# A change to a kernel

A Trainium2 kernel in raw Bass. Each change is traced through the code before it is run; then its result is given, and at the end why.

## The inputs

From the reference program:

~~~python
D_MODEL = 1024
BATCH = 1
SEQ = 512
DEPTH = 1
HEAD_DIM = 64
ATTN_SCALE = HEAD_DIM ** -0.5
QBLK = 128
A_HEADS = 8
A_LATENT = 128
IDX_HEADS = 8
IDX_DIM = 64
IDX_SCALE = (IDX_HEADS * IDX_DIM) ** -0.5
TOPK_MAX = 256
B_HEADS = 4
C_GROUPS = ((128, 1), (512, 4), (2048, 16))
C_HEADS_PER_GROUP = 4
C_HEADS = C_HEADS_PER_GROUP * len(C_GROUPS)
N_BUCKETS = 32
MAX_DISTANCE = 2048
N_BIAS_HEADS = A_HEADS + B_HEADS + C_HEADS
D_FF = -(-8 * D_MODEL // (3 * 256)) * 256
N_BRANCH = 3
IN_SPLITS = (A_HEADS * HEAD_DIM, A_LATENT, IDX_HEADS * IDX_DIM, IDX_DIM, IDX_HEADS,
             B_HEADS * 2 * HEAD_DIM, B_HEADS * 2 * HEAD_DIM, B_HEADS * 2 * HEAD_DIM,
             C_HEADS * HEAD_DIM, C_HEADS * HEAD_DIM, C_HEADS * HEAD_DIM,
             D_MODEL, D_MODEL, D_MODEL)
IN_WIDTH = sum(IN_SPLITS)
EPS = 1e-6
kernel_name = 'hybrid_dsa_diff_dilated_gated_block'
_drawn_inputs = setup_inputs
def setup_inputs(seed: int = 0) -> dict:
    key = jax.random.key(seed)
    ks = jax.random.split(key, 24)
    f32 = jnp.float32
    nrm = lambda k, shape, s: jax.random.normal(k, shape, f32) * s
    gain = lambda k, shape: 1.0 + 0.02 * jax.random.normal(k, shape, f32)
    L, D = DEPTH, D_MODEL
    return {
        'x': nrm(ks[0], (BATCH, SEQ, D), 1.0),
        'c': nrm(ks[1], (BATCH, D), 1.0),
        'w_ada': nrm(ks[2], (L, D, 6 * D), D ** -0.5),
        'b_ada': nrm(ks[3], (L, 6 * D), 0.02),
        'g_norm1': gain(ks[4], (L, D)),
        'w_in': nrm(ks[5], (L, D, IN_WIDTH), D ** -0.5),
        'w_uk': nrm(ks[6], (L, A_HEADS, HEAD_DIM, A_LATENT), HEAD_DIM ** -0.5),
        'w_uv': nrm(ks[7], (L, A_HEADS, A_LATENT, HEAD_DIM), A_LATENT ** -0.5),
        'g_kv': gain(ks[8], (L, A_LATENT)),
        'lam_q1': nrm(ks[9], (L, HEAD_DIM), 0.1),
        'lam_k1': nrm(ks[10], (L, HEAD_DIM), 0.1),
        'lam_q2': nrm(ks[11], (L, HEAD_DIM), 0.1),
        'lam_k2': nrm(ks[12], (L, HEAD_DIM), 0.1),
        'g_subln': gain(ks[13], (L, 2 * HEAD_DIM)),
        'w_branch_a': nrm(ks[14], (L, A_HEADS * HEAD_DIM, D), (A_HEADS * HEAD_DIM) ** -0.5),
        'w_branch_b': nrm(ks[15], (L, B_HEADS * 2 * HEAD_DIM, D), (B_HEADS * 2 * HEAD_DIM) ** -0.5),
        'w_branch_c': nrm(ks[16], (L, C_HEADS_PER_GROUP * HEAD_DIM, D), (C_HEADS_PER_GROUP * HEAD_DIM) ** -0.5),
        'w_out': nrm(ks[17], (L, D, D), D ** -0.5),
        'g_norm2': gain(ks[18], (L, D)),
        'w_gate_up': nrm(ks[19], (L, D, 2 * D_FF), D ** -0.5),
        'w_down': nrm(ks[20], (L, D_FF, D), D_FF ** -0.5),
        'rel_bias': nrm(ks[21], (N_BUCKETS, N_BIAS_HEADS), 0.5),
        'g_final': gain(ks[22], (D,)),
    }
def setup_inputs(seed=0):
    import zlib
    import numpy as np
    out = dict(_drawn_inputs(seed))
    spreads = {}
    factors = {'g_norm1': 4.097,
     'g_kv': 8.0,
     'lam_q1': 22.987,
     'lam_k1': 34.566,
     'lam_k2': 40.128,
     'g_subln': 28.778,
     'g_norm2': 4.641,
     'g_final': 8.138,
     'lam_q2': 8.0}
    for name, (base, spread) in spreads.items():
        noise = np.random.default_rng([zlib.crc32(name.encode()), seed]).standard_normal(out[name].shape)
        drawn = base * np.exp(spread * noise) if base else spread * noise
        out[name] = __import__('jax').numpy.asarray(drawn.astype(out[name].dtype))
    for name, factor in factors.items():
        out[name] = (out[name] * factor).astype(out[name].dtype)
    return out
~~~

## The kernel

This version passes the check below. Parts that the changes do not touch are left out, as marked.

~~~python
from contextlib import ExitStack
import concourse.bass as bass
from concourse import mybir
F32 = mybir.dt.float32
F32R = mybir.dt.float32r
ALU = mybir.AluOpType
ACT = mybir.ActivationFunctionType
P = 128
D = 1024
S = 512
KT = D // P
NBLK = S // P
DH = 64
A_H, B_H, C_H = 8, 4, 4
DFF = 2816
FT = DFF // P
CW = 256
TOPK = 128
EPS = 1e-6
ATTN_SCALE = DH ** -0.5
IDX_SCALE = (8 * 64) ** -0.5
LAM_INIT = 0.8 - 0.6
BIG = 1e30
UNSEEN = -3.0e38
TAKEN = -3.4e38
COL_AQ, COL_AKV, COL_IQ, COL_IKW = 0, 512, 640, 1152
COL_BQ, COL_BK, COL_BV = 1224, 1736, 2248
COL_CQ, COL_CK, COL_CV = 2760, 3528, 4296
COL_Z = 5064
W_AB, W_C0, W_C1 = 640, 384, 256
FL_AB = 0
# ... lines 32 to 34 left out
FL_W = FL_C2 + 4 * W_C1
ROW_AB, ROW_C0, ROW_C1, ROW_C2, ROW_W = 0, 640, 1024, 1280, 1536
CH_A, CH_CQK, CH_CV, CH_BQK, CH_BV, CH_Z, CH_OUT, CH_GU, CH_DN, CH_END = 0, 6, 12, 14, 18, 20, 40, 44, 66, 78
TL_A, TL_CQK, TL_CV, TL_ATT = 0, 14, 26, 30
MIX_C1, MIX_A, MIX_B, N_MIX = 16, 32, 64, 80
N_STEP = 88
STEP_OC = 49
Z_STEPS = (66, 69, 72, 76, 80, 84)
NL_RING, NLB_RING = 4, 7
def transposed_upto(v):
    return min(v - 3 if v < MIX_B else v - 2, N_MIX - 1)
def multiplied_upto(v):
    return min((v - 3 if v < MIX_B else v - 2) - 1, N_MIX - 1)
def transposes_at(v):
    return range(max(transposed_upto(v - 1) + 1, 0), transposed_upto(v) + 1)
def products_at(v):
    return range(max(multiplied_upto(v - 1) + 1, 0), multiplied_upto(v) + 1)
def subs_of(v):
    return [v] if v < MIX_B else [MIX_B + 2 * (v - MIX_B), MIX_B + 2 * (v - MIX_B) + 1]
def mix_of(k):
    return k if k < MIX_B else MIX_B + (k - MIX_B) // 2
def blk_of(v):
    return v // 4 if v < MIX_A else v % 4
def width_of(v):
    if v < MIX_C1:
        return P if v < 4 else 2 * P
    if v < MIX_A:
        return 2 * P
    return P * (v % 4 + 1)
def index_steps(t):
    return range(4 * (t - 7), 4 * (t - 7) + 4) if t < 10 else range(12 + 3 * (t - 10), 15 + 3 * (t - 10))
def qlat_at(v):
    return (v - 30) // 4 if 30 <= v < 62 and (v - 30) % 4 == 0 else None
def uv_after(p):
    return (p - 36) // 4 if 36 <= p <= 64 and p % 4 == 0 else None
def ob_at(v):
    return (v - 73) // 4 if 73 <= v <= 85 and (v - 73) % 4 == 0 else None
def dense_at(v):
    if v < MIX_A:
        return ("bqk", v // 4), range(2 * (v % 4), 2 * (v % 4) + 2)
    n, part = divmod(v - MIX_A - 2, 4)
    if 0 <= n < 8 and part < 3:
        return ("bv", n), (range(0, 3), range(3, 6), range(6, 8))[part]
    for n, v0 in enumerate(Z_STEPS):
        if v0 <= v < v0 + 3:
            return ("z", n), (range(0, 3), range(3, 6), range(6, 8))[v - v0]
    return None
def dense_ending_at(v):
    d = dense_at(v)
    return d[0] if d is not None and KT - 1 in d[1] else None
def chunk_starting_at(v):
    return {0: 14, 8: 15, 16: 16, 24: 17, MIX_A + 2: 18, MIX_A + 18: 19, Z_STEPS[0]: 20, Z_STEPS[2]: 21,
            Z_STEPS[4]: 22}.get(v)
def attention_tiles():
    names = []
    for v in range(N_STEP):
        if qlat_at(v) is not None:
            names.append(("qlat", qlat_at(v)))
        if dense_at(v) is not None and 0 in dense_at(v)[1]:
            names.append(dense_at(v)[0])
        for p in products_at(v):
            if uv_after(p) is not None:
                names.append(("uv", uv_after(p)))
        if v == STEP_OC:
            names += [("oc", 0), ("oc", 1)]
        if ob_at(v) is not None:
            names.append(("ob", ob_at(v)))
    return {n: TL_ATT + t for t, n in enumerate(names)}
ATT_TILE = attention_tiles()
TL_Z = TL_ATT + len(ATT_TILE)
TL_OUT = TL_Z + 42
def tile_z(g):
    return TL_Z + 6 + 12 * (g - 1) if g else TL_Z
def chunk_z(g):
    return CH_Z + 5 * g
TL_GU = TL_OUT + 8
TL_DN = TL_GU + 44
assert TL_Z % 2 == 0
def use(n, i=0, per=0):
    assert per % 2 == 0
    return n % 2, n // 2 + (per // 2) * i
def hybrid_block(nc, a, out):
    ctx = ExitStack()
    def place(name, at_kb, shape, dt=F32):
        return nc.alloc_sbuf_tensor_at(name, shape, dt, offset=16512 + int(at_kb * 1024))
    def sem(name):
        return ctx.enter_context(nc.semaphore(name))
    with ctx:
# ... lines 123 to 131 left out
        R = 84.5
# ... lines 133 to 143 left out
        ada1_sum = [place(f"ada1_sum{g}", R + 103 + 4 * g, [P, D]) for g in range(2)]
        aq_T = place("aq_T", R + 0, [P, 4, S])
        kv_T = place("kv_T", R + 8, [P, S])
        kv_nat = place("kv_nat", R + 10, [P, NBLK, P])
        score = place("score", R + 12, [P, 1152])
# ... lines 149 to 156 left out
        cv = place("cv", R + 57, [P, NBLK, 3 * CW])
        bqk = place("bqk", R + 69, [P, 8, S])
        bv = place("bv", R + 85, [P, NBLK, 2 * CW])
        nl = [place(f"nl{b}", R + 17 + 2 * b, [P, S]) for b in range(NL_RING)]
        w_uk = place("w_uk_sb", R + 25, [P, 4, P])
# ... lines 162 to 165 left out
        oa_lo = place("oa_lo", R + 41, [P, 4, S], F32R)
        ob_hi = place("ob_hi", R + 49, [P, 4, S], F32R)
        ob_lo = place("ob_lo", R + 57, [P, 4, S], F32R)
        oc_hi = place("oc_hi", R + 93, [P, 2, S], F32R)
        oc_lo = place("oc_lo", R + 97, [P, 2, S], F32R)
        o_near = place("o_near", R + 101, [P, NBLK, CW])
        o_far = place("o_far", R + 105, [P, NBLK, CW + 8])
        tab = [place(f"tab{b}", R + 109.25 + 2 * b, [P, S]) for b in range(2)]
        tab_near = place("tab_near", R + 109.25, [P, C_H, 2 * P])
        tab_far = place("tab_far", R + 113.25, [P, C_H, 2 * P])
        tm = [place(f"tm{b}", R + 113.25 + 2 * b, [P, S]) for b in range(2)]
        qlat = [place(f"qlat{b}", R + 117.25 + 2 * b, [P, S]) for b in range(2)]
        nlb = [place(f"nlb{b}", R + 113.25 + 2 * b, [P, S]) for b in range(3)]
        w_uv = place("w_uv_sb", R + 121.25, [P, A_H, DH])
        mg_lo = place("mg_lo", R + 0, [P, KT, S], F32R)
        z0 = place("z0", R + 0, [P, 6, S])
        ada3 = place("ada3", 0, [P, KT, D])
        ada3_sum = place("ada3_sum", R + 21, [P, D])
        sig_a = place("sig_a", R + 17, [P, 2, S])
        sig_b = place("sig_b", R + 21, [P, 2, S])
        mg = place("mg", R + 25, [P, 2, S])
        gate_t = place("gate_t", R + 29, [P, 2, S])
        ada2_sum = place("ada2_sum", R + 101, [P, D])
        ada2 = [place(f"ada2_{b}", R + 105 + 8 * b, [P, 2, D]) for b in range(2)]
        mg_hi = place("mg_hi", R + 69, [P, KT, S], F32R)
# ... lines 191 to 207 left out
        def col(n):
            taken[0] += n
            assert taken[0] <= 768
            return cst[:, taken[0] - n:taken[0]]
# ... lines 212 to 224 left out
        def bank(name):
            return ctx.enter_context(nc.psum_tensor(name, [P, S], F32))
# ... lines 227 to 231 left out
        row_dram = nc.dram_tensor("row_flat", [1, FL_W], F32, kind="Internal").ap()
        rep_dram = nc.dram_tensor("row_copies", [P, FL_W], F32, kind="Internal").ap()
        far_dram = nc.dram_tensor("far_rows", [S, CW + 8], F32, kind="Internal").ap()
# ... lines 235 to 341 left out
        def wait_tile_made(eng, t, i=0, per=0):
            b, k = use(t, i, per)
            eng.wait_ge(tile_made[b], k + 1)
        def out_bank(b, half_):
            return [[s_ps[0], s_ps[1], o_ps[0], o_ps[1]], [t_ps[1], tile_ps[0], tile_ps[1], s_ps[0]]][half_][b]
        def xt_bank(kt):
            return [s_ps[0], s_ps[1], t_ps[0], t_ps[1]][kt % 4]
        def wait_tile_out(eng, t):
            b, k = use(t)
            eng.wait_ge(tile_out[b], k + 1)
        def nl_of(k):
            if k < MIX_B:
                return nl[k % NL_RING], (k - NL_RING if k >= NL_RING else None)
            j = k - MIX_B
            b = (nlb + nl)[j % NLB_RING]
            if j < 3:
                return b, None
            return b, (MIX_B - 7 + j if j < 7 else mix_of(k - NLB_RING))
        def table_of(v):
            w = width_of(v)
            if v < MIX_C1:
                return tab_near[:, v % 4, 2 * P - w:2 * P]
            if v < MIX_A:
                return tab_far[:, v % 4, :]
            return tab[(v // 4) % 2][:, S - w:S]
        w_in = a["w_in"][0]
        def cols(c0, n):
            return w_in[:, c0:c0 + n].rearrange("(k p) n -> p k n", p=P)
# ... lines 370 to 372 left out
            def load(n, parts):
                s, k = use(n)
                if k:
                    sp.wait_ge(w_split[s], k)
                for kt, c0, src in parts:
                    sp.dma_start(w_raw[s][:, 0:kt, c0:c0 + src.shape[2]], src).then_inc(w_loaded[s], 16)
                    n_loaded[s] += 1
# ... lines 380 to 410 left out
            def branch_cols(name, g):
                return a[name][0][:, g * CW:(g + 1) * CW].rearrange("(k p) n -> p k n", p=P)
            def toeplitz(f0, pitch, n_rows, w):
                dims = [[FL_W - 1, P]] + ([[pitch, n_rows]] if n_rows > 1 else []) + [[1, w]]
                return bass.AP(tensor=rep_dram.tensor, offset=f0 + P - 1, ap=dims)
# ... lines 416 to 450 left out
            def load_ada2(n, j):
                if j < 2:
                    sp.wait_ge(mod_made, n + 2)
                else:
                    sp.wait_ge(ada2_added, 8 * n + 2 * (j - 1))
                sp.dma_start(ada2[j % 2][:], a["w_ada"][0][2 * j * P:2 * (j + 1) * P, (n + 2) * D:(n + 3) * D]
                             .rearrange("(k p) n -> p k n", p=P)).then_inc(ada2_in[j % 2], 16)
# ... lines 458 to 471 left out
            def load_main(n, src):
                s, k = use(n)
                sp.wait_ge(w_split[s], k)
                sp.dma_start(w_raw[s][:, 0:src.shape[0] // P, :], src.rearrange("(k p) n -> p k n", p=P)) \
                    .then_inc(w_loaded[s], 16)
# ... lines 477 to 519 left out
            def power(n, dst, src, w):
                pool.wait_ge(pow_in, n)
                pool.tensor_tensor(dst, src, half[:, 0:w], ALU.pow).then_inc(pow_out, 1)
# ... lines 523 to 533 left out
            def mask_table(v):
                h, i = divmod(v - MIX_A, 4)
                if i == 0:
                    return
                w = width_of(v)
                off = P * i * (i + 1) // 2 - P
                pool.wait_ge(tab_in[h % 2], 16 * (h // 2 + 1))
                pool.wait_ge(mask_ready, 1)
                pool.wait_ge(shifted, max(v - 1, MIX_A))
                pool.tensor_tensor(tm[v % 2][:, 0:w], table_of(v), score[:, off:off + w], ALU.add) \
                    .then_inc(masked, 1)
# ... lines 545 to 560 left out
            def add_squares(m, total, src, made):
                pool.wait_ge(made, m + 1)
                n = 2 + 2 * (total + m)
                if m:
                    pool.tensor_tensor(sq_t[:], src, src, ALU.mult).then_inc(pool_seq, 1)
                    pool.wait_ge(pool_seq, n + 1)
                    pool.tensor_tensor(sq_acc[:], sq_acc[:], sq_t[:], ALU.add).then_inc(pool_seq, 1)
                else:
                    pool.tensor_tensor(sq_acc[:], src, src, ALU.mult).then_inc(pool_seq, 2)
                pool.wait_ge(pool_seq, n + 2)
# ... lines 571 to 585 left out
        def _(pe):
            def chunk_ready(n, i=0, per=0):
                s, k = use(n, i, per)
                pe.wait_ge(w_split[s], k + 1)
                return s
            def tile_start(t, i=0, per=0):
                b, k = use(t, i, per)
                if t >= 2:
                    pe.wait_ge(tile_out[b], k)
                return b
            def project(s, t, x_hi, x_lo, kts, m0, mw=P, i=0, per=0, first=True, last=True, ready=None):
                b = tile_start(t, i, per) if first else use(t, i, per)[0]
                for n, (kw, kx) in enumerate(kts):
# ... lines 599 to 609 left out
            def project_two(n, t, i=0, per=0, tper=0, mw=(P, P), x=(h_hi, h_lo), kts=straight, ready=None):
                s = chunk_ready(n, i, per)
                for m in range(2):
                    project(s, t + m, *x, kts, m * P, mw[m], i, tper, ready=None if m else ready)
            def mod_columns(sums, n, m0, i=0):
                for m in range(n):
                    mm = pe.matmul(mod_ps[:, bass.ds(m0 + m + 8 * i, 1)], sums[:, m * P:(m + 1) * P], ones[:, 0:1],
                                   start=True, stop=True)
                mm.then_inc(mod_made, 1)
# ... lines 619 to 622 left out
            for j in range(3):
                pe.matmul([t_ps[0], t_ps[1], s_ps[1]][j][0:24, :], relb[:, :], onehot[:, j * S:(j + 1) * S],
                          start=True, stop=True).then_inc(pe0, 1)
            pe.wait_ge(x_scaled, NBLK)
            pe.wait_ge(brow_out, 3)
# ... lines 628 to 639 left out
            def index_scores(n):
                h, i = n // 3, n % 3 + 1
                if n >= 4:
                    pe.wait_ge(idx_relu, n - 3)
                ps = [s_ps[0], s_ps[1], t_ps[0], t_ps[1]][n % 4]
                pe.matmul(ps[:, 0:P * (i + 1)], iq_split[:, h, i * P:(i + 1) * P],
                          ik_hi[:, 0:P * (i + 1)], start=True, stop=False)
                pe.matmul(ps[:, 0:P * (i + 1)], iq_split[:, h, i * P:(i + 1) * P],
                          ik_lo[:, 0:P * (i + 1)], start=False, stop=True).then_inc(idx_made, 1)
            s = chunk_ready(3)
            project(s, 6, h_hi, h_lo, straight, 0)
# ... lines 651 to 683 left out
            def turn_values(m):
                wait_tile_out(pe, TL_CV + m)
                if m >= 2:
                    pe.wait_ge(cv_copied, m - 1)
                for r in range(NBLK):
                    mm = pe.transpose(t_ps[m % 2][:, r * P:(r + 1) * P], pt[m % 2][:, r * P:(r + 1) * P], ident[:])
                mm.then_inc(cv_turned, 1)
# ... lines 691 to 699 left out
            def near(t, h):
                return cqk[DH * (h % 2):DH * (h % 2) + DH, t + h // 2, :]
            def scores(k):
                v = mix_of(k)
                w, i = width_of(v), blk_of(v)
                if k >= 2:
                    pe.wait_ge(shifted, k - 1)
                ps = s_ps[k % 2]
                if v < MIX_C1:
                    h = v % 4
                    mm = pe.matmul(ps[:, 0:w], near(0, h)[:, i * P:(i + 1) * P],
                                   near(6, h)[:, (i + 1) * P - w:(i + 1) * P], start=True, stop=True)
                elif v < MIX_A:
                    h, r = v % 4, (v - MIX_C1) // 4
                    for g in range(2):
                        mm = pe.matmul(ps[:, g * P:(g + 1) * P], near(2 + 2 * g, h)[:, r * P:(r + 1) * P],
                                       near(8 + 2 * g, h)[:, r * P:(r + 1) * P], start=True, stop=True)
                elif v < MIX_B:
                    h = (v - MIX_A) // 4
                    if i == 0:
                        wait_tile_out(pe, ATT_TILE["qlat", h])
                    mm = pe.matmul(ps[:, 0:w], qlat[h % 2][:, i * P:(i + 1) * P], kv_T[:, 0:w], start=True, stop=True)
                else:
                    h, m = (v - MIX_B) // 4, k % 2
                    mm = pe.matmul(ps[:, 0:w], bqk[DH * m:DH * m + DH, h, i * P:(i + 1) * P],
                                   bqk[DH * m:DH * m + DH, 4 + h, 0:w], start=True, stop=True)
                mm.then_inc(scores_made, 1)
            def transpose_probs(v):
                if v < MIX_A:
                    pe.wait_ge(exped, v + 1)
                elif v < MIX_B:
                    pe.wait_ge(normed, v - MIX_A + 1)
                else:
                    pe.wait_ge(mixed, v - MIX_B + 1)
# ... lines 734 to 739 left out
            def times_values(v):
                if v == MIX_B:
                    wait_tile_out(pe, ATT_TILE["bv", 6])
                    wait_tile_out(pe, ATT_TILE["bv", 7])
                pe.wait_ge(pt_ready, v + 1)
                g = v // 4
                if v % 4 == 0 and g >= 2:
                    if v < MIX_A + 8:
                        pe.wait_ge(o_read[g % 2], g // 2)
                    elif v < MIX_B + 8:
                        pe.wait_ge(olat_in, g - 2 - MIX_A // 4 + 1)
                    else:
                        pe.wait_ge(ob_scaled, g - 2 - MIX_B // 4 + 1)
                o, p_t, nj = o_ps[g % 2], pt[v % 2], width_of(v) // P
                for j in range(nj):
                    p_j, flags = p_t[:, j * P:(j + 1) * P], dict(start=j == 0, stop=j == nj - 1)
                    if v < MIX_C1:
                        h, i = v % 4, v // 4
                        mm = pe.matmul(o[:, h * DH:(h + 1) * DH], p_j, cv[:, i + 1 - nj + j, h * DH:(h + 1) * DH],
                                       **flags)
                    elif v < MIX_A:
                        h, r = v % 4, (v - MIX_C1) // 4
                        c0 = CW * (1 + j) + h * DH
                        mm = pe.matmul(o[:, h * DH:(h + 1) * DH], p_j, cv[:, r, c0:c0 + DH], **flags)
                    elif v < MIX_B:
                        i = v % 4
                        mm = pe.matmul(o[:, i * P:(i + 1) * P], kv_nat[:, j, :], p_j, **flags)
                    else:
                        h, i = (v - MIX_B) // 4, v % 4
                        mm = pe.matmul(o[:, i * P:(i + 1) * P], p_j, bv[:, j, h * P:(h + 1) * P], **flags)
                if v % 4 == 3:
                    mm.then_inc(o_made[g % 2], 1)
                else:
                    mm.then_inc(pt_used, 1)
            def latent_queries(h):
                b = tile_start(ATT_TILE["qlat", h])
                if h == 0:
                    pe.wait_ge(wu_in, 32)
                d0 = DH * (h % 2)
                pe.matmul(tile_ps[b][:], w_uk[d0:d0 + DH, h // 2, :], aq_T[d0:d0 + DH, h // 2, :],
                          start=True, stop=True).then_inc(tile_made[b], 1)
            def up_values(h):
                b = tile_start(ATT_TILE["uv", h])
                pe.wait_ge(olat_in, h + 1)
                pe.matmul(tile_ps[b][0:DH, :], w_uv[:, h, :], olat[:], start=True, stop=True) \
                    .then_inc(tile_made[b], 1)
            def transpose_c(t):
                b = tile_start(ATT_TILE["oc", t])
                pe.wait_ge(oc_mixed, NBLK)
                for r in range(NBLK):
                    mm = pe.transpose(tile_ps[b][:, r * P:(r + 1) * P], o_near[:, r, t * P:(t + 1) * P], ident[:])
                mm.then_inc(tile_made[b], 1)
            def transpose_b(h):
                b = tile_start(ATT_TILE["ob", h])
                pe.wait_ge(ob_scaled, h + 1)
                for r in range(NBLK):
                    mm = pe.transpose(tile_ps[b][:, r * P:(r + 1) * P], olat[:, r * P:(r + 1) * P], ident[:])
                mm.then_inc(tile_made[b], 1)
            def project_z(v):
                if chunk_starting_at(v) is not None:
                    chunk_ready(chunk_starting_at(v))
                (_, n), kts = dense_at(v)
                project((CH_Z + n // 2) % 2, ATT_TILE["z", n], h_hi, h_lo, [(k, k) for k in kts], n % 2 * P,
                        first=0 in kts, last=KT - 1 in kts)
            def project_b(v):
                if chunk_starting_at(v) is not None:
                    chunk_ready(chunk_starting_at(v))
                (kind, n), kts = dense_at(v)
                t = ATT_TILE[kind, n]
                if kind == "bqk":
                    project((CH_BQK + n // 2) % 2, t, h_hi, h_lo, [(k, k) for k in kts], n % 2 * P,
                            first=0 in kts, last=KT - 1 in kts)
                    return
                s, r = (CH_BV + n // 4) % 2, n % 4
                b = tile_start(t) if 0 in kts else t % 2
                for kt in kts:
                    hh, hl = h_hi[:, kt, r * P:(r + 1) * P], h_lo[:, kt, r * P:(r + 1) * P]
                    pe.matmul(tile_ps[b][:, 0:CW], hh, w_hi[s][:, kt, :], start=kt == 0, stop=False)
                    pe.matmul(tile_ps[b][:, 0:CW], hh, w_lo[s][:, kt, :], start=False, stop=False)
                    mm = pe.matmul(tile_ps[b][:, 0:CW], hl, w_hi[s][:, kt, :], start=False, stop=kt == KT - 1)
                if KT - 1 in kts:
                    mm.then_inc(tile_made[b], 1)
            pe.wait_ge(idx_relu, 24)
            pe.wait_ge(kv_ready, 1)
            for v in range(N_STEP):
                if qlat_at(v) is not None:
                    latent_queries(qlat_at(v))
                if v == MIX_B:
                    wait_tile_out(pe, ATT_TILE["bqk", 6])
                    wait_tile_out(pe, ATT_TILE["bqk", 7])
                if v < MIX_A:
                    if v % 2 == 0:
                        scores(v)
                        scores(v + 1)
                elif v < N_MIX:
                    for k in subs_of(v):
                        scores(k)
                if dense_at(v) is not None:
                    if dense_at(v)[0][0] == "z":
                        project_z(v)
# ... lines 840 to 847 left out
                for p in products_at(v):
                    times_values(p)
                    if uv_after(p) is not None:
                        up_values(uv_after(p))
                if v == STEP_OC:
                    transpose_c(0)
                    transpose_c(1)
                if ob_at(v) is not None:
                    transpose_b(ob_at(v))
            four, of_c = straight[0:4], [(4, 0), (5, 1)]
            project_two(chunk_z(0) + 3, TL_Z + 0, x=(oa_hi, oa_lo), kts=four)
            wait_tile_out(pe, ATT_TILE["ob", 2])
            wait_tile_out(pe, ATT_TILE["ob", 3])
            project_two(chunk_z(0) + 4, TL_Z + 2, x=(ob_hi, ob_lo), kts=four)
            project_two(chunk_z(0) + 4, TL_Z + 4, x=(oc_hi, oc_lo), kts=of_c)
            for g in range(1, 4):
                ch, tl = chunk_z(g), tile_z(g)
                project_two(ch + 0, tl + 0)
                project_two(ch + 1, tl + 2, x=(oa_hi, oa_lo), kts=four)
# ... lines 867 to 883 left out
            def sum_squares(n):
                pe.wait_ge(squared, n)
                for r in range(NBLK):
                    pe.matmul(t_ps[0][:, 8 * r:8 * r + 1], sq_acc[:, r * P:(r + 1) * P], ones[:, 0:1],
                              start=r == 0, stop=False)
                pe.wait_ge(last_sq, n)
                for r in range(NBLK):
                    mm = pe.matmul(t_ps[0][:, 8 * r:8 * r + 1], sq_last[:, r * P:(r + 1) * P], ones[:, 0:1],
                                   start=False, stop=r == NBLK - 1)
                mm.then_inc(ssq_made, 1)
# ... lines 894 to 913 left out
            def untranspose(half_):
                for b in range(NBLK):
                    if half_ == 1 and b == NBLK - 1:
                        pe.wait_ge(o_done[0], 1)
                    for j in range(4):
                        mm = pe.transpose(out_bank(b, half_)[:, j * P:(j + 1) * P],
                                          x2g[:, 4 * half_ + j, b * P:(b + 1) * P], ident[:])
                    mm.then_inc(ot_made[half_], 1)
# ... lines 922 to 927 left out
        def _(act):
            def make_hi(n, t_before, i=0, per=0, tper=0, used=None, kt=KT):
                s, k = use(n, i, per)
                act.wait_ge(w_loaded[s], (k + 1) * 16 + (16 if s == 0 and n >= 2 else 0))
                if used is not None:
                    act.wait_ge(dn_used, used)
                elif t_before is not None:
                    wait_tile_made(act, t_before, i, tper)
                nc.scalar.activation(w_hi[s][:, 0:kt, :], w_raw[s][:, 0:kt, :], ACT.Copy).then_inc(w_hi_made[s], 1)
            def evacuate(t, dst, scale=1.0, i=0, per=0, width=S, parts=P):
                wait_tile_made(act, t, i, per)
                b = t % 2
                nc.scalar.activation(dst, tile_ps[b][0:parts, 0:width], ACT.Copy, scale=scale) \
                    .then_inc(tile_out[b], 1)
# ... lines 942 to 953 left out
            for j, ps in enumerate((t_ps[0], t_ps[1], s_ps[1])):
                act.wait_ge(pe0, j + 2)
                act.activation(brow[:, j * S:(j + 1) * S], ps[0:24, :], ACT.Copy).then_inc(brow_out, 1)
            for kt in range(KT):
                act.wait_ge(xt_made, kt + 1)
# ... lines 959 to 966 left out
            def query_hi(t):
                wait_tile_made(act, t)
                act.activation(iq_split[0:DH, 2 * t, :], tile_ps[t % 2][0:DH, :], ACT.Copy)
                act.activation(iq_split[DH:P, 2 * t + 1, :], tile_ps[t % 2][DH:P, :], ACT.Copy).then_inc(iq_hi_made, 1)
# ... lines 971 to 982 left out
            def index_relu(n):
                w = P * (n % 3 + 2)
                act.wait_ge(idx_made, n + 1)
                if n >= 4:
                    act.wait_ge(idx_added, n - 3)
                act.activation(relu_t[n % 4][:, 0:w], [s_ps[0], s_ps[1], t_ps[0], t_ps[1]][n % 4][:, 0:w], ACT.Relu) \
                    .then_inc(idx_relu, 1)
# ... lines 990 to 1009 left out
            def evacuate_residues(t, dst, scale=1.0):
                wait_tile_made(act, t)
                nc.scalar.activation(dst.rearrange("p (r t) -> p r t", r=4),
                                     tile_ps[t % 2][:].rearrange("p (t r) -> p r t", r=4), ACT.Copy, scale=scale) \
                    .then_inc(tile_out[t % 2], 1)
            for i in range(3):
                for j, scale in enumerate((-ATTN_SCALE, 1.0)):
                    make_hi(CH_CQK + 2 * i + j + 1, TL_CQK + 4 * i + 2 * j - 1)
                    for m in range(2):
                        t, dst = TL_CQK + 4 * i + 2 * j + m, cqk[:, 2 * i + 6 * j + m, :]
                        if i == 0:
                            evacuate(t, dst, scale)
                        else:
                            evacuate_residues(t, dst, scale)
            def copy_turned(m):
                act.wait_ge(cv_turned, m + 1)
                act.activation(cv[:, :, CW + m * P:CW + (m + 1) * P],
                               t_ps[m % 2][:].rearrange("p (r c) -> p r c", r=4), ACT.Copy).then_inc(cv_copied, 1)
# ... lines 1028 to 1038 left out
            def exponentials(k):
                act.wait_ge(shifted, k + 1)
                b = nl_of(k)[0][:, 0:width_of(mix_of(k))]
                act.activation(b, b, ACT.Exp, bias=negmax[:, k:k + 1], scale=-1.0,
                               accum_out=expsum[:, k:k + 1]).then_inc(exped, 1)
            def copy_transposed(v):
                w = width_of(v)
                act.wait_ge(transposed, v + 1)
                if v >= 2:
                    u = v - 2
                    if u % 4 == 3:
                        act.wait_ge(o_made[u // 4 % 2], u // 4 // 2 + 1)
                    else:
                        act.wait_ge(pt_used, u + 1 - (u + 1) // 4)
                act.activation(pt[v % 2][:, 0:w], t_ps[v % 2][:, 0:w], ACT.Copy).then_inc(pt_ready, 1)
            def split_hi(name, dst, parts=P, scale=1.0):
                t = ATT_TILE[name]
                wait_tile_made(act, t)
                act.activation(dst, tile_ps[t % 2][0:parts, :], ACT.Copy, scale=scale).then_inc(att_hi, 1)
            for v in range(N_STEP):
                if v and dense_ending_at(v - 1) is not None:
                    kind, n = dense_ending_at(v - 1)
                    if kind == "z":
                        evacuate(ATT_TILE["z", n], z0[:, n, :])
                    elif kind == "bqk":
                        evacuate(ATT_TILE["bqk", n], bqk[:, n // 2 // 2 * 2 + n // 2 % 2 * 4 + n % 2, :],
                                 1.0 if n // 2 % 2 else -ATTN_SCALE)
                    else:
                        evacuate(ATT_TILE["bv", n], bv[:, n % 4, n // 4 * CW:(n // 4 + 1) * CW], width=CW)
                for p in products_at(v - 1):
                    if uv_after(p) is not None:
                        h = uv_after(p)
                        d0 = DH * (h % 2)
                        split_hi(("uv", h), oa_hi[d0:d0 + DH, h // 2, :], DH)
                if v < N_MIX:
                    for k in subs_of(v):
                        exponentials(k)
                if v == 0:
                    copy_turned(3)
                if v and chunk_starting_at(v - 1) is not None:
                    n = chunk_starting_at(v - 1)
                    before = {14: TL_CV + 3, 18: ATT_TILE["bqk", 7], 19: ATT_TILE["bv", 3], 20: ATT_TILE["bv", 7],
                              21: ATT_TILE["z", 1], 22: ATT_TILE["z", 3]}
                    make_hi(n + 1, before[n] if n in before else ATT_TILE[dense_at(v - 2)[0]],
                            kt=4 if n + 1 == chunk_z(0) + 3 else KT)
                if qlat_at(v) is not None:
                    h = qlat_at(v)
                    evacuate(ATT_TILE["qlat", h], qlat[h % 2][:])
                if v == 42:
                    act.wait_ge(c_dif_made, 1)
                    act.activation(c_exp2, c_dif, ACT.Exp).then_inc(c_exped, 1)
                for t in transposes_at(v):
                    copy_transposed(t)
                for p in products_at(v):
                    if MIX_A <= p < MIX_B and p % 4 == 3:
                        g = p // 4
                        act.wait_ge(o_made[g % 2], g // 2 + 1)
                        if p > MIX_A + 3:
                            wait_tile_made(act, ATT_TILE["uv", (p - MIX_A) // 4 - 1])
                        act.activation(olat[:], o_ps[g % 2][:], ACT.Copy).then_inc(olat_in, 1)
                    if MIX_B <= p and p % 4 == 3:
                        g, h = p // 4, (p - MIX_B) // 4
                        act.wait_ge(o_made[g % 2], g // 2 + 1)
                        if h:
# ... lines 1103 to 1107 left out
                if v == STEP_OC:
                    split_hi(("oc", 0), oc_hi[:, 0, :])
                    split_hi(("oc", 1), oc_hi[:, 1, :])
                if ob_at(v) is not None:
                    split_hi(("ob", ob_at(v)), ob_hi[:, ob_at(v), :], scale=g_sub_s)
            def gates(t0, dst, after):
                for m in range(2):
                    wait_tile_out(act, after + m)
                    wait_tile_made(act, t0 + m)
                    act.activation(dst[:, m, :], tile_ps[(t0 + m) % 2][:], ACT.Sigmoid) \
                        .then_inc(tile_out[(t0 + m) % 2], 1)
            def merge_hi(g):
                for m in range(2):
                    n = 2 * g + m
                    act.wait_ge(merged, n + 1)
                    act.activation(mg_hi[:, n, :], mg[:, m, :], ACT.Copy).then_inc(mg_hi_made, 1)
            act.wait_ge(wc_in, 16)
            make_hi(chunk_z(0) + 4, ATT_TILE["z", 5], kt=6)
            for n in range(6):
                wait_tile_out(act, ATT_TILE["z", n])
                act.activation(z0[:, n, :], z0[:, n, :], ACT.Sigmoid).then_inc(sig0_made, 1)
            make_hi(chunk_z(1), TL_Z + 1)
            merge_hi(0)
            for g in range(1, 4):
                ch, tl = chunk_z(g), tile_z(g)
                make_hi(ch + 1, tl - 1, kt=4)
                gates(tl + 0, sig_a, tl - 2)
# ... lines 1135 to 1187 left out
        def _(dve):
            steps = [0]
            def link(ins):
                steps[0] += 1
                ins.then_inc(dve_seq, 1)
                dve.wait_ge(dve_seq, steps[0])
            def make_lo(n, i=0, per=0, kt=KT):
                s, k = use(n, i, per)
                dve.wait_ge(w_hi_made[s], k + 1)
                dve.tensor_tensor(w_lo[s][:, 0:kt, :], w_raw[s][:, 0:kt, :], w_hi[s][:, 0:kt, :].bitcast(F32),
                                  ALU.subtract) \
                    .then_inc(w_split[s], 1)
# ... lines 1200 to 1245 left out
            def query_lo(t):
                dve.wait_ge(iq_hi_made, t + 1)
                for h, (d0, d1) in ((2 * t, (0, DH)), (2 * t + 1, (DH, 0))):
                    ins = dve.tensor_tensor(iq_split[d1:d1 + DH, h, :], tile_ps[t % 2][d0:d0 + DH, :],
                                            iq_split[d0:d0 + DH, h, :].bitcast(F32), ALU.subtract)
                ins.then_inc(tile_out[t % 2], 1)
# ... lines 1252 to 1265 left out
            def index_add(n):
                h, i = n // 3, n % 3 + 1
                c0, w = blocks[i]
                acc = score[:, c0:c0 + w]
                dve.wait_ge(idx_relu, n + 1)
                if h:
                    dve.wait_ge(idx_added, n - 2)
                dve.scalar_tensor_tensor(out=acc, in0=relu_t[n % 4][:, 0:w], scalar=i_w[:, 8 * i + h:8 * i + h + 1],
                                         in1=acc if h else seen[:, S - w:S], op0=ALU.mult, op1=ALU.add) \
                    .then_inc(idx_added, 1)
# ... lines 1276 to 1316 left out
            dve.wait_ge(kvt_made, 1)
            dve.tensor_copy(kv_T[:], o_ps[1][:]).then_inc(kv_ready, 1)
            assert TOPK == 8 * 4 * (3 + 1)
            with dve.Fori(0, 3) as i:
# ... lines 1321 to 1330 left out
            def shift(k):
# ... lines 1332 to 1339 left out
                if MIX_A <= v < MIX_B:
# ... lines 1341 to 1344 left out
                    else:
                        dve.wait_ge(tab_in[h % 2], 16 * (h // 2 + 1))
                elif v >= MIX_B and v % 4 == 0:
                    h = (v - MIX_B) // 4 + A_H
                    dve.wait_ge(tab_in[h % 2], 16 * (h // 2 + 1))
                b, before = nl_of(k)
                if before is not None:
                    dve.wait_ge(transposed, before + 1)
                dve.tensor_tensor_reduce(out=b[:, 0:w], in0=s_ps[k % 2][:, 0:w], in1=table, scale=1.0, scalar=3e38,
                                         op0=ALU.add, op1=ALU.min, accum_out=negmax[:, k:k + 1]) \
                    .then_inc(shifted, 1)
            def split_lo(n, name, dst, hi, parts=P, scale=None):
                t = ATT_TILE[name]
                dve.wait_ge(att_hi, n + 1)
                src = tile_ps[t % 2][0:parts, :]
                if scale is None:
                    dve.tensor_tensor(dst, src, hi.bitcast(F32), ALU.subtract).then_inc(tile_out[t % 2], 1)
                else:
                    dve.scalar_tensor_tensor(out=dst, in0=src, scalar=scale, in1=hi.bitcast(F32), op0=ALU.mult,
                                             op1=ALU.subtract).then_inc(tile_out[t % 2], 1)
            n_split = 0
            for v in range(N_STEP):
                if v < N_MIX:
                    shift(subs_of(v)[0])
                for p in products_at(v - 1):
                    if uv_after(p) is not None:
                        h = uv_after(p)
                        d0 = DH * (h % 2)
                        split_lo(n_split, ("uv", h), oa_lo[d0:d0 + DH, h // 2, :], oa_hi[d0:d0 + DH, h // 2, :], DH)
                        n_split += 1
                if v >= 2 and chunk_starting_at(v - 2) is not None:
                    n = chunk_starting_at(v - 2) + 1
                    make_lo(n, kt=4 if n == chunk_z(0) + 3 else KT)
                if MIX_A <= v - 1 < MIX_B:
                    dve.wait_ge(exped, v)
                    dve.reciprocal(recip[:, v - 1:v], expsum[:, v - 1:v]).then_inc(recip_made, 1)
                if MIX_B <= v - 1 < N_MIX:
                    k0, k1 = subs_of(v - 1)
                    dve.wait_ge(exped, k1 + 1)
                    dve.reciprocal(recip[:, k0:k1 + 1], expsum[:, k0:k1 + 1]).then_inc(recip_made, 1)
                if MIX_B <= v < N_MIX:
                    shift(subs_of(v)[1])
                if MIX_B <= v - 1 < N_MIX:
                    k0, k1 = subs_of(v - 1)
                    w = width_of(v - 1)
                    dve.wait_ge(normed, v - MIX_A)
                    b0, b1 = nl_of(k0)[0][:, 0:w], nl_of(k1)[0][:, 0:w]
                    dve.scalar_tensor_tensor(out=b0, in0=b0, scalar=recip[:, k0:k0 + 1], in1=b1, op0=ALU.mult,
                                             op1=ALU.add).then_inc(mixed, 1)
                for p in products_at(v):
                    if p < MIX_A and p % 4 == 3:
                        g = p // 4
                        dve.wait_ge(o_made[g % 2], g // 2 + 1)
                        dst = o_near[:, g, :] if g < 4 else o_far[:, g - 4, 0:CW]
                        dve.tensor_copy(dst, o_ps[g % 2][:, 0:CW]).then_inc(o_read[g % 2], 1)
                        if g == 7:
                            dve.wait_ge(exped, MIX_A)
                            dve.tensor_copy(o_far[:, :, CW:CW + 4],
                                            negmax[:, 16:32].rearrange("p (r h) -> p r h", h=4))
                            dve.tensor_copy(o_far[:, :, CW + 4:CW + 8],
                                            expsum[:, 16:32].rearrange("p (r h) -> p r h", h=4)) \
                                .then_inc(far_packed, 1)
                def by_head(x):
                    return x.rearrange("p (b h) -> p b h", h=4)
# ... lines 1409 to 1434 left out
                h = (v - 71) // 4
                if v >= 71 and (v - 71) % 4 == 0 and h < B_H:
                    dve.wait_ge(ob_sq, 4 * h + 4)
                    cols4 = ms_b[:, 4 * h:4 * h + 4]
                    dve.tensor_scalar(cols4, cols4, EPS, None, ALU.add).then_inc(pow_in, 1)
                h = (v - 72) // 4
                if v >= 72 and (v - 72) % 4 == 0 and h < B_H:
                    g = MIX_B // 4 + h
                    dve.wait_ge(pow_out, 3 + h)
                    if h == 0:
                        wait_tile_made(dve, ATT_TILE["uv", A_H - 1])
                    else:
                        wait_tile_made(dve, ATT_TILE["ob", h - 1])
                    for i in range(NBLK):
                        ins = dve.tensor_scalar(olat[:, i * P:(i + 1) * P], o_ps[g % 2][:, i * P:(i + 1) * P],
# ... lines 1450 to 1460 left out
            def product(t, dst, gate):
                wait_tile_made(dve, t)
                dve.tensor_tensor(dst, tile_ps[t % 2][:], gate, ALU.mult).then_inc(tile_out[t % 2], 1)
            def add_ada2(n, j):
                b = j % 2
                dve.wait_ge(ada2_in[b], 32 * n + 16 * (j // 2 + 1))
                for k in range(2 * j, 2 * j + 2):
                    if k:
                        dve.wait_ge(ada2_added, 8 * n + k)
                        dve.scalar_tensor_tensor(out=ada2_sum[:], in0=ada2[b][:, k % 2, :], scalar=c_act[:, k:k + 1],
                                                 in1=ada2_sum[:], op0=ALU.mult, op1=ALU.add).then_inc(ada2_added, 1)
                    else:
                        dve.wait_ge(mod_made, n + 2)
                        dve.tensor_scalar(ada2_sum[:], ada2[b][:, 0, :], c_act[:, 0:1], None, ALU.mult) \
                            .then_inc(ada2_added, 1)
            def merge_lo(g):
                for m in range(2):
                    n = 2 * g + m
                    dve.wait_ge(mg_hi_made, n + 1)
                    dve.tensor_tensor(mg_lo[:, n, :], mg[:, m, :], mg_hi[:, n, :].bitcast(F32), ALU.subtract) \
                        .then_inc(mg_split, 1)
            def merge_two(g):
                for m in range(2):
                    dve.wait_ge(tile_out[m], use(tile_z(g) + (8 if g else 2) + m)[1] + 1)
                    dve.tensor_tensor(mg[:, m, :], mg[:, m, :], gate_t[:, m, :], ALU.add).then_inc(gate_seq, 1)
            def merge_three(g, t0, gate):
                for m in range(2):
                    dve.wait_ge(gate_seq, 2 * g + m + 1)
                    product(t0 + m, gate_t[:, m, :], gate[:, m, :])
                for m in range(2):
                    wait_tile_out(dve, t0 + m)
                    dve.tensor_tensor(mg[:, m, :], mg[:, m, :], gate_t[:, m, :], ALU.add).then_inc(merged, 1)
                merge_lo(g)
# ... lines 1494 to 1530 left out
            def add_ada3(k):
                if k % 2 == 0:
                    dve.wait_ge(ada3_in[k // 2], 16)
                if k:
                    dve.wait_ge(ada3_added, k)
                    dve.scalar_tensor_tensor(out=ada3_sum[:], in0=ada3[:, k, :], scalar=c_act[:, k:k + 1],
                                             in1=ada3_sum[:], op0=ALU.mult, op1=ALU.add).then_inc(ada3_added, 1)
                else:
                    dve.tensor_scalar(ada3_sum[:], ada3[:, 0, :], c_act[:, 0:1], None, ALU.mult) \
                        .then_inc(ada3_added, 1)
# ... lines 1541 to 1549 left out
            def mean_square(n):
                dve.wait_ge([x1_made, x2_made][n - 1], KT)
                dve.tensor_tensor(sq_last[:], x1[:, KT - 1, :], x1[:, KT - 1, :], ALU.mult).then_inc(last_sq, 1)
                dve.wait_ge(ssq_made, n)
                sums = t_ps[0][:, 0:8 * NBLK].rearrange("p (r e) -> p r e", e=8)[:, :, 0]
                dve.tensor_scalar(ms_n, sums, 1.0 / D, EPS, ALU.mult, ALU.add).then_inc(pow_in, 1)
# ... lines 1556 to 1600 left out
_INS = ["x", "c", "w_ada", "b_ada", "g_norm1", "w_in", "w_uk", "w_uv", "g_kv", "lam_q1", "lam_k1", "lam_q2", "lam_k2",
# ... lines 1602 to 1606 left out
    def bucket(dist):
        n = np.maximum(dist, 0)
        nf = np.maximum(n, 1).astype(np.float32)
        large = 16 + (np.log(nf / np.float32(16)) / np.float32(math.log(2048 / 16)) * np.float32(16)).astype(np.int32)
        return np.where(n < 16, n, np.minimum(large, 31))
    hot = np.zeros((33, ROW_W), np.float32)
    def fill(c0, dist, seen, step=1):
        for j, (d, ok) in enumerate(zip(dist, seen)):
            hot[bucket(d * step) if ok else 32, c0 + j] = -1.0 if ok else BIG
# ... lines 1616 to 1623 left out
def kernel(**inputs):
# ... lines 1625 to 1630 left out
    for name in _INS + ["bucket_onehot"]:
        x = bias_onehot() if name == "bucket_onehot" else _np.ascontiguousarray(inputs[name])
        arrays[f"in_{name}_dram"] = x
        args[name] = nc.dram_tensor(f"in_{name}_dram", x.shape, _mybir.dt.from_np(x.dtype), kind="ExternalInput").ap()
    out = nc.dram_tensor("out_0_dram", (1, S, D), F32, kind="ExternalOutput").ap()
# ... lines 1636 to 1639 left out
~~~

## The check

Each version is built for the chip and then run in the instruction-level simulator with its race detector on. The run must end, and the outputs must be finite and agree with the reference within bounds. A version can fail by a data race, a semaphore race, a deadlock, NaN or inf, wrong values, a read of memory that it has not written, or a refusal by the build. The simulator fills memory that was never written with NaN and refuses most reads of bytes that still belong to an earlier tile.

## Change 1, to the kernel above

~~~diff
--- before.py
+++ after.py
@@ -64,9 +64,9 @@
 def index_steps(t):
     return range(4 * (t - 7), 4 * (t - 7) + 4) if t < 10 else range(12 + 3 * (t - 10), 15 + 3 * (t - 10))
 def qlat_at(v):
-    return (v - 30) // 4 if 30 <= v < 62 and (v - 30) % 4 == 0 else None
+    return {30: (0,), 34: (1,), 37: (2, 3), 45: (4, 5), 53: (6, 7)}.get(v, ())
 def uv_after(p):
-    return (p - 36) // 4 if 36 <= p <= 64 and p % 4 == 0 else None
+    return {37: 0, 41: 1, 44: 2, 49: 3, 53: 4, 57: 5, 61: 6, 65: 7}.get(p)
 def ob_at(v):
     return (v - 73) // 4 if 73 <= v <= 85 and (v - 73) % 4 == 0 else None
 def dense_at(v):
@@ -88,8 +88,8 @@
 def attention_tiles():
     names = []
     for v in range(N_STEP):
-        if qlat_at(v) is not None:
-            names.append(("qlat", qlat_at(v)))
+        for h in qlat_at(v):
+            names.append(("qlat", h))
         if dense_at(v) is not None and 0 in dense_at(v)[1]:
             names.append(dense_at(v)[0])
         for p in products_at(v):
@@ -175,6 +175,7 @@
         tab_far = place("tab_far", R + 113.25, [P, C_H, 2 * P])
         tm = [place(f"tm{b}", R + 113.25 + 2 * b, [P, S]) for b in range(2)]
         qlat = [place(f"qlat{b}", R + 117.25 + 2 * b, [P, S]) for b in range(2)]
+        qlat.append(aq_T[:, 0, :])
         nlb = [place(f"nlb{b}", R + 113.25 + 2 * b, [P, S]) for b in range(3)]
         w_uv = place("w_uv_sb", R + 121.25, [P, A_H, DH])
         mg_lo = place("mg_lo", R + 0, [P, KT, S], F32R)
@@ -718,7 +719,7 @@
                     h = (v - MIX_A) // 4
                     if i == 0:
                         wait_tile_out(pe, ATT_TILE["qlat", h])
-                    mm = pe.matmul(ps[:, 0:w], qlat[h % 2][:, i * P:(i + 1) * P], kv_T[:, 0:w], start=True, stop=True)
+                    mm = pe.matmul(ps[:, 0:w], qlat[h % 3][:, i * P:(i + 1) * P], kv_T[:, 0:w], start=True, stop=True)
                 else:
                     h, m = (v - MIX_B) // 4, k % 2
                     mm = pe.matmul(ps[:, 0:w], bqk[DH * m:DH * m + DH, h, i * P:(i + 1) * P],
@@ -822,8 +823,8 @@
             pe.wait_ge(idx_relu, 24)
             pe.wait_ge(kv_ready, 1)
             for v in range(N_STEP):
-                if qlat_at(v) is not None:
-                    latent_queries(qlat_at(v))
+                for h in qlat_at(v):
+                    latent_queries(h)
                 if v == MIX_B:
                     wait_tile_out(pe, ATT_TILE["bqk", 6])
                     wait_tile_out(pe, ATT_TILE["bqk", 7])
@@ -1058,12 +1059,10 @@
             for v in range(N_STEP):
                 if v and dense_ending_at(v - 1) is not None:
                     kind, n = dense_ending_at(v - 1)
-                    if kind == "z":
-                        evacuate(ATT_TILE["z", n], z0[:, n, :])
-                    elif kind == "bqk":
+                    if kind == "bqk":
                         evacuate(ATT_TILE["bqk", n], bqk[:, n // 2 // 2 * 2 + n // 2 % 2 * 4 + n % 2, :],
                                  1.0 if n // 2 % 2 else -ATTN_SCALE)
-                    else:
+                    elif kind == "bv":
                         evacuate(ATT_TILE["bv", n], bv[:, n % 4, n // 4 * CW:(n // 4 + 1) * CW], width=CW)
                 for p in products_at(v - 1):
                     if uv_after(p) is not None:
@@ -1081,12 +1080,14 @@
                               21: ATT_TILE["z", 1], 22: ATT_TILE["z", 3]}
                     make_hi(n + 1, before[n] if n in before else ATT_TILE[dense_at(v - 2)[0]],
                             kt=4 if n + 1 == chunk_z(0) + 3 else KT)
-                if qlat_at(v) is not None:
-                    h = qlat_at(v)
-                    evacuate(ATT_TILE["qlat", h], qlat[h % 2][:])
+                for h in qlat_at(v):
+                    evacuate(ATT_TILE["qlat", h], qlat[h % 3][:, :])
                 if v == 42:
                     act.wait_ge(c_dif_made, 1)
                     act.activation(c_exp2, c_dif, ACT.Exp).then_inc(c_exped, 1)
+                if dense_ending_at(v) is not None and dense_ending_at(v)[0] == "z":
+                    n = dense_ending_at(v)[1]
+                    evacuate(ATT_TILE["z", n], z0[:, n, :])
                 for t in transposes_at(v):
                     copy_transposed(t)
                 for p in products_at(v):
@@ -1372,9 +1373,12 @@
                         d0 = DH * (h % 2)
                         split_lo(n_split, ("uv", h), oa_lo[d0:d0 + DH, h // 2, :], oa_hi[d0:d0 + DH, h // 2, :], DH)
                         n_split += 1
-                if v >= 2 and chunk_starting_at(v - 2) is not None:
-                    n = chunk_starting_at(v - 2) + 1
-                    make_lo(n, kt=4 if n == chunk_z(0) + 3 else KT)
+                def next_lo():
+                    if v >= 2 and chunk_starting_at(v - 2) is not None:
+                        n = chunk_starting_at(v - 2) + 1
+                        make_lo(n, kt=4 if n == chunk_z(0) + 3 else KT)
+                if v < MIX_B:
+                    next_lo()
                 if MIX_A <= v - 1 < MIX_B:
                     dve.wait_ge(exped, v)
                     dve.reciprocal(recip[:, v - 1:v], expsum[:, v - 1:v]).then_inc(recip_made, 1)
@@ -1391,6 +1395,8 @@
                     b0, b1 = nl_of(k0)[0][:, 0:w], nl_of(k1)[0][:, 0:w]
                     dve.scalar_tensor_tensor(out=b0, in0=b0, scalar=recip[:, k0:k0 + 1], in1=b1, op0=ALU.mult,
                                              op1=ALU.add).then_inc(mixed, 1)
+                if v >= MIX_B:
+                    next_lo()
                 for p in products_at(v):
                     if p < MIX_A and p % 4 == 3:
                         g = p // 4
~~~

### Trace

1. Hunks in order.
 - `qlat_at` now returns tuples: 30:(0), 34:(1), 37:(2,3), 45:(4,5), 53:(6,7). `uv_after` maps p = 37, 41, 44, 49, 53, 57, 61, 65.
 - `attention_tiles` iterates the tuples, which moves tile numbers and so `tile_ps` parity and the `tile_made`/`tile_out` counts.
 - `qlat` gains a third slot, `aq_T[:, 0, :]`.
 - `scores` reads `qlat[h % 3]`.
 - PE loops over `latent_queries`.
 - ACT's z evacuation leaves the head of step v+1 for step v, before `copy_transposed`.
 - ACT evacuates latents to `qlat[h % 3]`.
 - DVE's `make_lo` goes after the `mixed` instruction for v >= MIX_B.

2. Tile numbering. MIX_A = 32, MIX_B = 64, N_MIX = 80. Products are p = v-4 below v = 64, p = 60 and 61 at v = 64, then p = v-3. The uv tiles fall at v = 41, 45, 48, 53, 57, 61, 64, 68. Offsets from TL_ATT:
 - bqk 0-7; qlat0 8; qlat1 9; bv0 10; qlat2 11; qlat3 12; bv1 13; uv0 14; bv2 15.
 - qlat4 16; qlat5 17; uv1 18; bv3 19; uv2 20; oc 21, 22; bv4 23; qlat6 24; qlat7 25; uv3 26; bv5 27; uv4 28; bv6 29; uv5 30; bv7 31; uv6 32.
 - z0 33; uv7 34; z1 35; z2 36; ob0 37; z3 38; ob1 39; z4 40; ob2 41; z5 42; ob3 43.

 There are 44, so TL_Z = 74, even as the assert asks. PE's visible order within a step (qlat, scores, dense, products with uv, oc, ob) matches the naming order.

3. Could the paired latents deadlock at v = 37? qlat2 (11) needs qlat1 (9), evacuated in ACT step 34. qlat3 (12) shares a bank with bv0 (10), whose last part is v = 36. ACT step 37 begins with `evacuate(ATT_TILE["bv", n], ...)`, ahead of its `exponentials(37)`. That evacuation needs nothing from PE step 37, so PE gets through to `scores(37)`. bv1 (13) at 38 then waits for qlat2, drained in ACT step 37.

4. Middle trip, v = 45. qlat4 (16) needs uv0 (14), drained by DVE `split_lo` in step 42. qlat5 (17) needs bv2 (15), evacuated first in ACT step 45. uv1 (18) in the same PE step needs qlat4 out; ACT does that after `exponentials(45)`, whose scores PE issued before its products. No `make_hi` falls in ACT step 45. No cycle appears.

5. Last pair, v = 53. qlat6 (24) needs oc1 (22). Its DVE split is in left-out lines; ACT's half is at step 49, and uv2 at p = 44 still precedes it, so the `att_hi` order remains uv0, uv1, uv2, oc0, oc1. qlat7 (25) needs bv4 (23), evacuated at the head of ACT step 53. uv3 (26) needs qlat6, drained in ACT step 53. The same pattern holds.

6. Does the third slot destroy live queries? `latent_queries(h)` reads `aq_T[d0:d0 + DH, h // 2, :]`; plane 0 serves only heads 0 and 1. The first write to the slot is qlat2, after `wait_tile_made` for tile 11. Heads 0 and 1 were issued earlier on PE, and ACT had waited for both of their `tile_made` counts. The Trainium skill's TensorE page also states that matmuls complete in program order. Heads 4 to 7 read planes 2 and 3. Plane 0 is safe.

7. Slot reuse. Head h is read at v = 32+4h to 35+4h.
 - Slot 0: head 0 ends at 35, head 3 is made at 37; head 3 ends at 47, head 6 is made at 53.
 - Slot 1: head 1 ends at 39, head 4 is made at 45; head 4 ends at 51, head 7 is made at 53.
 - Slot 2: head 2 ends at 43, head 5 is made at 45.

 Each new product is issued after the old reads and the evacuation waits for its `tile_made`. Readers wait `wait_tile_out(pe, ATT_TILE["qlat", h])` at i = 0. Slicing an SBUF access pattern again is an ordinary operation, and the matmul operand keeps 128 partitions of F32.

8. Aliases. `z0` lies at R+0, so `z0[:, 0, :]` is the same bytes as slot 2. Its last reader is `scores(55)`, and z0's `tile_made` comes at v = 68 on PE. Plane 4 overlaps `kv_T` and plane 5 `kv_nat`, whose reads end with v = 63 and p = 63; those planes are written at steps 82 and 86. `nlb[2]` aliases `qlat[0]`: `shift(66)` consumes scores issued after head 6's last score at 59. These are ordered.

9. Does moving uv break `olat`? ACT fills it at p = 35+4h, steps 39, 43, 47, 51, 55, 59, 63, 66. `up_values(h)` waits `olat_in` >= h+1: steps 41, 45, 48, 53, 57, 61, 64, 68, each later than its fill. The overwrite for head h waits for uv h-1: step 43 against 41, 51 against 48, 63 against 61, 66 against 64. DVE's reuse at v = 72 waits for uv 7, made at 68. Left-out ACT lines 1103 to 1107 cannot be checked, but ACT step 69 has already waited for uv7. `olat` holds.

10. Could the earlier z evacuation hang ACT? z parts end at 68, 71, 74, 78, 82, 86. ACT step 68 waits for z0's `tile_made` before `copy_transposed(66)`. Before that product PE needs scores of step 68 and earlier tiles; its transposes depend on `mixed` from DVE step 67 and on a `t_ps` buffer drained by ACT step 66. Even if the left-out PE lines put transposes first, none needs ACT's later copy. z1 (35) needs z0 (33), now out in step 68; ob0 (37) at 73 needs z1, out at 71. z2's bank is not ob0's. z5 drains at step 86, below N_STEP = 88, so every z tile is evacuated.

11. Two engines increment `tile_out`. Is a count ambiguous? Successive same-parity tiles cannot start until the previous one is out, because `tile_start` waits for k. For instance uv7 (34) waits for uv6 (32), and z2 (36) for uv7. The increments on each semaphore are serialized through PE.

12. `next_lo` for v >= 64 runs at 68, 74, 82. Its `make_hi` is at 67, 73, 81, with waits on bv7, z1 and z3, all made by 64, 71 and 78. Chunk 21 is first needed at 72, chunk 22 at 80, chunk 23 after the loop. The `normed` wait now ahead of it does not concern weights. Below 64 it stays put. The closure is called at once, so v is current.

13. Forecast: no fault follows from the printed lines. The riskiest new access is ACT writing `qlat[2]` over `aq_T`; `evacuate`'s `wait_tile_made` after PE's earlier latents closes it. The remaining doubt lies in left-out lines that might test `qlat_at` or place the oc split. A pass is expected.

Verdict before the run: it passes the check (chance of passing: 88 in 100).

### Result

The version passed the check. It also gave the right result on a Trainium2 chip.

## Why change 1 passed

A near version deadlocked:

~~~text
DeadlockException: Deadlock detected!
simulate(): machine quiescent with 12 timeline(s) still parked — deadlock:
  Core 0: ACT waits for PE, PE waits for ACT.
  The program has branches, so an instruction said to be still to come may never run.
  Core 0: ACT is stuck at I-5309 (Activation, kernel.py:1058): tile_made0 (Sem106) is 26 and must be >= 27. PE I-2318 (Matmult, kernel.py:791) would add 1, but comes 4 instructions after I-2314, where PE is stuck; 41 more instructions would add to it.
[cut]
~~~

From that version to this one:

~~~diff
--- before.py
+++ after.py
@@ -67,5 +67,5 @@
     return {30: (0,), 34: (1,), 37: (2, 3), 45: (4, 5), 53: (6, 7)}.get(v, ())
 def uv_after(p):
-    return (p - 37) // 4 if 37 <= p <= 65 and p % 4 == 1 else None
+    return {37: 0, 41: 1, 44: 2, 49: 3, 53: 4, 57: 5, 61: 6, 65: 7}.get(p)
 def ob_at(v):
     return (v - 73) // 4 if 73 <= v <= 85 and (v - 73) % 4 == 0 else None
~~~

The tightest place is the bank shared by `("uv", 2)` and `("oc", 1)`. Their offsets are 20 and 22, so with `TL_ATT` = 30 they are tiles 50 and 52, both in `tile_ps[0]`. `tile_start` lets `transpose_c(1)` write only after tile 50 is out, which needs ACT's `split_hi` and then DVE's `split_lo`. Both loops do these one step after PE makes the tile, under `for p in products_at(v - 1)`.

The entry `44: 2` keeps this right. p = 44 falls at v = 48, so the uv split stands at the head of ACT's step 49, ahead of `split_hi(("oc", 1), oc_hi[:, 1, :])` at `STEP_OC` = 49.

The near version put uv 2 at p = 45, hence v = 49, with its split in ACT's step 50. The tile numbers are the same. ACT in step 49 then waits for tile 52, PE waits for tile 50 to leave, and ACT would run the `split_hi` that its release needs only in step 50.

The message fits: tile 52 needs `tile_made0` >= 27, the value ACT lacks, and I-2318 is four instructions past I-2314, as the last of four transposes is. The message does not name what I-2314 waits for. `transpose_c` has only two waits, and `transpose_c(0)`, whose tile ACT had already taken, had passed `oc_mixed`, so what remains is the wait on `tile_out[0]`. The rule is the code's: a tile's drain must precede, on its engine, any wait for the next tile of that bank.

The trace in hindsight. The forecast was right. Step 5 came nearest to the deciding place with "uv2 at p = 44 still precedes it", but it used this for the order of `att_hi`; it did not state that oc1 (22) needs uv2 (20) out before ACT's step 49 waits for oc1. Step 2's numbering supplies the parity that shows it. Steps 6 to 8 soundly close the third query slot, and step 10 the earlier z evacuation. Step 5 rested on the left-out DVE split of the oc tiles, step 9 noted left-out ACT lines, and step 10 allowed for left-out PE lines. The passing run settles these doubts for the simulator, and the chip gave the right result too.

To carry over. When products are moved among steps that share alternating PSUM tiles, check for each tile that the drain of the tile two before it stands earlier on the draining engine than that engine's wait for the new tile, especially where one step makes several tiles.
